# A change to a kernel

A Trainium2 kernel in Tile. Each change is traced through the code before it is run; then its result is given, and at the end why.

## The inputs

From the reference program:

~~~python
D_MODEL = 1024
BATCH = 1
SEQ = 512
DEPTH = 1
HG_HEADS = 4
HG_HD = 128
HG_WIDTH = HG_HEADS * HG_HD
HG_CHUNK = 64
NSA_HEADS = 8
NSA_KV_HEADS = 2
NSA_HD = 64
NSA_GROUP = NSA_HEADS // NSA_KV_HEADS
NSA_WIDTH = NSA_HEADS * NSA_HD
NSA_KV_WIDTH = NSA_KV_HEADS * NSA_HD
N_BRANCH = 3
CMP_BLOCK = 32
CMP_STRIDE = 16
CMP_HIDDEN = 256
SLC_BLOCK = 64
SLC_TOPK = 16
SLC_Q_CHUNK = 64
WIN = 512
WIN_Q_BLOCK = 128
MIX_WIDTH = HG_WIDTH + NSA_WIDTH
ROPE_DIM = NSA_HD // 4
ROPE_THETA = 500000.0
D_FF = 2816
CONV_W = 3
EPS = 1e-6
NEG = -1e30
IN_SIZES = [HG_WIDTH] * 4 + [NSA_WIDTH] + [NSA_KV_WIDTH] * 6 + [N_BRANCH * NSA_HEADS]
IN_COLS = sum(IN_SIZES)
kernel_name = "hymba_hgrn2_nsa_convffn_adaln"
_drawn_inputs = setup_inputs
def setup_inputs(seed: int = 0) -> dict:
    key = jax.random.key(seed)
    ks = jax.random.split(key, 24)
    f32 = jnp.float32
    def nrm(k, shape, s):
        return jax.random.normal(k, shape, f32) * s
    return {
        "x": nrm(ks[0], (BATCH, SEQ, D_MODEL), 1.0),
        "c": nrm(ks[1], (BATCH, D_MODEL), 1.0),
        "positions": (jnp.arange(SEQ, dtype=jnp.int32)[None]
                      + jax.random.randint(ks[2], (BATCH, 1), 0, 4096, dtype=jnp.int32)),
        "w_ada": nrm(ks[3], (DEPTH, D_MODEL, 6 * D_MODEL), D_MODEL ** -0.5),
        "b_ada": nrm(ks[4], (DEPTH, 6 * D_MODEL), 0.02),
        "norm1_g": 1.0 + nrm(ks[5], (DEPTH, D_MODEL), 0.02),
        "w_in": nrm(ks[6], (DEPTH, D_MODEL, IN_COLS), D_MODEL ** -0.5),
        "lb_logits": nrm(ks[7], (DEPTH + 1, HG_WIDTH), 1.0),
        "hg_norm_g": 1.0 + nrm(ks[8], (DEPTH, HG_HD), 0.02),
        "q_norm_g": 1.0 + nrm(ks[9], (DEPTH, NSA_HD), 0.02),
        "k_norm_g": 1.0 + nrm(ks[10], (DEPTH, N_BRANCH, NSA_HD), 0.02),
        "pe_cmp": nrm(ks[11], (DEPTH, 2, CMP_BLOCK, NSA_HD), 0.02),
        "w_cmp1": nrm(ks[12], (DEPTH, 2, CMP_BLOCK * NSA_HD, CMP_HIDDEN), (CMP_BLOCK * NSA_HD) ** -0.5),
        "w_cmp2": nrm(ks[13], (DEPTH, 2, CMP_HIDDEN, NSA_HD), CMP_HIDDEN ** -0.5),
        "w_out": nrm(ks[14], (DEPTH, MIX_WIDTH, D_MODEL), MIX_WIDTH ** -0.5),
        "norm2_g": 1.0 + nrm(ks[15], (DEPTH, D_MODEL), 0.02),
        "w_up": nrm(ks[16], (DEPTH, D_MODEL, 2 * D_FF), D_MODEL ** -0.5),
        "conv_w": nrm(ks[17], (DEPTH, CONV_W, 2 * D_FF), CONV_W ** -0.5),
        "conv_b": nrm(ks[18], (DEPTH, 2 * D_FF), 0.02),
        "w_down": nrm(ks[19], (DEPTH, D_FF, D_MODEL), D_FF ** -0.5),
    }
def setup_inputs(seed=0):
    import zlib
    import numpy as np
    out = dict(_drawn_inputs(seed))
    spreads = {}
    factors = {'norm1_g': 6.484,
     'hg_norm_g': 8.0,
     'q_norm_g': 8.0,
     'k_norm_g': 8.0,
     'pe_cmp': 64.0,
     'norm2_g': 17.031,
     'conv_b': 19.956}
    for name, (base, spread) in spreads.items():
        noise = np.random.default_rng([zlib.crc32(name.encode()), seed]).standard_normal(out[name].shape)
        drawn = base * np.exp(spread * noise) if base else spread * noise
        out[name] = __import__('jax').numpy.asarray(drawn.astype(out[name].dtype))
    for name, factor in factors.items():
        out[name] = (out[name] * factor).astype(out[name].dtype)
    return out
~~~

## The kernel

This version passes the check below. Parts that the changes do not touch are left out, as marked.

~~~python
from contextlib import ExitStack
import numpy as np
import concourse.bass as bass
import concourse.tile as tile
from concourse import mybir
from concourse._compat import with_exitstack
F32 = mybir.dt.float32
F32R = mybir.dt.float32r
BF16 = mybir.dt.bfloat16
I32 = mybir.dt.int32
U8 = mybir.dt.uint8
AF = mybir.ActivationFunctionType
ALU = mybir.AluOpType
AX = mybir.AxisListType
PSUM = bass.MemoryType.PSUM
P = 128
T = 512
NT = T // P
D = 1024
KT = D // P
FF = 2816
NFF = FF // P
EPS = 1e-6
NEG = -1e30
HD = 64
NCMP = 31
WARM = 8
WARM2 = 8
NPE = 3
AHD = 3
WARM3 = 8
WARM4 = 6
PGP = 0
FLU = 1
FO = 1
FP1 = 4
FP3 = 6
LAG = 4
AN = 70
DN = 28
L1N = 46
L0N = 19
ADN = 44
LEVELS = (1, 2, 4, 8, 16, 32, 64)
C_IDENT = 0
C_LMASK = 128
C_CMASK = C_LMASK + sum(P // n for n in LEVELS)
C_CAUS = C_CMASK + NT * 32
C_BLK = C_CAUS + P
C_INV = C_BLK + 4
C_ANY = C_INV + 8
C_COLS = C_ANY + NT
ROPE_INV = [1.0, 0.1939227432012558, 0.03760603070259094, 0.007292664609849453,
# ... lines 54 to 74 left out
def hybrid_layer_kernel(ctx: ExitStack, tc: tile.TileContext, d: dict, out: bass.AP, dbg=None):
    nc = tc.nc
    ve, sc, gp, pe, sp = nc.vector, nc.scalar, nc.gpsimd, nc.tensor, nc.sync
    cst = ctx.enter_context(tc.tile_pool(name="cst", bufs=1))
    gran = ctx.enter_context(tc.tile_pool(name="gran", bufs=32))
    wp = ctx.enter_context(tc.tile_pool(name="wp", bufs=2))
    tp = ctx.enter_context(tc.tile_pool(name="tp", bufs=2))
    sm = ctx.enter_context(tc.tile_pool(name="sm", bufs=4))
    psum = ctx.enter_context(tc.tile_pool(name="psum", bufs=8, space=PSUM))
    ctx.enter_context(tc.manual_schedule())
    uid = [0]
    def nm(s):
        uid[0] += 1
        return f"{s}_{uid[0]}"
    def G(shape, dt=F32, s="g"):
        return gran.tile([P] + list(shape), dt, tag="g", name=nm(s))
    def PS(s="ps"):
        return psum.tile([P, 512], F32, tag="b", name=nm(s))
    def TMP(shape, dt=F32, tag="tmp"):
        n = 1
        for a in shape[1:]:
            n *= a
        if n > 256:
            return tp.tile(shape, dt, tag="t2", name=nm(tag), bufs=8)
        return tp.tile(shape, dt, tag="t1", name=nm(tag), bufs=4)
    def SM(shape, tag, dt=F32):
        return sm.tile(shape, dt, tag=tag, name=nm(tag))
    def f32(ap):
        return ap.bitcast(F32)
    def split(hi, lo, src, eng=None):
        sc.copy(hi, src)
        (eng or ve).tensor_tensor(lo, src, f32(hi), ALU.subtract)
    def mm3(o, ah, al, bh, bl, start, stop):
        pe.matmul(o, ah, bh, start=start, stop=False, skip_group_check=True)
        pe.matmul(o, ah, bl, start=False, stop=False, skip_group_check=True)
        pe.matmul(o, al, bh, start=False, stop=stop, skip_group_check=True)
    def dump(name, ap):
        if dbg is not None:
            o = nc.dram_tensor("dbg_" + name, ap.shape, F32, kind="ExternalOutput").ap()
            sp.dma_start(o, f32(ap))
            dbg.append(name)
    def emit(*streams):
        st = [[0, max(n, 1), g] for g, n in streams]
        while st:
            e = min(st, key=lambda e: e[0] / e[1])
            e[0] += 1
            try:
                next(e[2])
            except StopIteration:
                st.remove(e)
    def chain(*gens):
        for g in gens:
            yield from g
# ... lines 128 to 135 left out
    def load(name, shape, *pieces):
        return name, shape, pieces
    def cols256(name, view, col, k0=0, nk=KT):
        return load(name, [nk, 256], (slice(None), view[:, k0:k0 + nk, col:col + 256]))
    loads = [load("q0", [4, 512], (slice(None), win_view[:, 0:4, 2048:2560])),
             load("q4", [4, 512], (slice(None), win_view[:, 4:8, 2048:2560])),
             cols256("ks", win_view, 2816), cols256("kw", win_view, 3072)]
    for k0 in (0, 4):
        loads.append(load(f"a{k0}", [4, 280], ((slice(None), slice(None), slice(0, 256)),
                                               win_view[:, k0:k0 + 4, 2560:2816]),
                          ((slice(None), slice(None), slice(256, 280)), win_view[:, k0:k0 + 4, 3328:3352])))
    loads += [cols256("hq0", win_view, 0), cols256("hf1", win_view, 768), cols256("hq1", win_view, 256)]
    hv_view = win_view[:, :, 1024:1536].rearrange("p k (h j e) -> p k h j e", h=2, j=2)
    for p in range(2):
        loads += [load(f"w1{m}", [2, 4, 256], *[((slice(None), b), w1_view[:, b, 4 * m:4 * m + 4, :])
                                                for b in range(2)]) for m in (2 * p, 2 * p + 1)]
        loads.append(load(f"hv{'eo'[p]}", [KT, 256], *[((slice(None), slice(None), slice(P * h, P * h + P)),
                                                      hv_view[:, :, h, p]) for h in range(2)]))
    loads += [cols256(f"hg{p}", win_view, 1536 + 256 * p) for p in range(2)]
    for c in range(2):
        loads += [load(f"{n}{c}", [4, 512], (slice(None), wo_view[:, k0:k0 + 4, 512 * c:512 * c + 512]))
                  for n, k0 in (("on", 4), ("oh", 0))]
    for f in range(NFF):
        loads.append(load(f"up{f}", [2, KT, P], *[((slice(None), s), wu_view[:, :, s * FF + f * P:s * FF + (f + 1) * P])
                                                  for s in range(2)]))
    for half in range(2):
        for k0 in range(0, NFF, 4):
            nk = min(4, NFF - k0)
            loads.append(load(f"dn{half}_{k0}", [nk, 512],
                              (slice(None), wd_view[:, k0:k0 + nk, half * 512:half * 512 + 512])))
    issued = []
    def issue():
        if len(issued) < len(loads):
            name, shape, pieces = loads[len(issued)]
            raw = wp.tile([P] + shape, F32, tag="raw", name=nm("raw"))
            for sl, src in pieces:
                sp.dma_start(raw[sl], src)
            issued.append(raw)
    taken = [0]
    def take(name):
        i = taken[0]
        assert loads[i][0] == name, (loads[i][0], name)
        while len(issued) < min(i + 2, len(loads)):
            issue()
        taken[0] += 1
        return issued[i]
    def parts(raw, eng=None, g=False):
        if g:
            hi, lo = (G(list(raw.shape)[1:], F32R, s="wg") for _ in range(2))
        else:
            hi = wp.tile(list(raw.shape), F32R, tag="whi", name=nm("whi"))
            lo = wp.tile(list(raw.shape), F32R, tag="wlo", name=nm("wlo"))
        split(hi, lo, raw, eng)
        return hi, lo
    ahead = []
    def piece(g=False):
        name, _, _ = loads[taken[0] - 1] if ahead_raw else loads[taken[0]]
        if not ahead_raw:
            raw = take(name)
# ... lines 195 to 198 left out
            elif raw.shape[1] == 4 and raw.shape[2] == 256:
                ahead_raw.append(raw)
            else:
                n = raw.shape[1] // 2 if raw.shape[2] == 256 else 2
                ahead_raw.extend(raw[:, a:a + n] for a in range(0, raw.shape[1], n))
        second = name.startswith("up") and len(ahead_raw) == 1
        ahead.append(parts(ahead_raw.pop(0), gp if second and PGP else None, g))
    ahead_raw = []
    def next_parts(more=True, g=False):
        if not ahead:
            piece(g)
        w = ahead.pop(0)
        if more:
            piece()
        return w
    crow = cst.tile([8, P], F32, name="crow")
    sp.dma_start(crow, d["c"].rearrange("b (k p) -> (b k) p", p=P))
    cb = cst.tile([P, C_COLS], F32, name="cb")
# ... lines 217 to 219 left out
    vrow = cst.tile([72, P], F32, name="vrow")
# ... lines 221 to 226 left out
    def load_ada():
        k = len(ada)
        r = []
        for half in range(2):
            t = G([4, 2, P], s="ada")
            for e in range(2):
                sp.dma_start(t[:, :, e], ada_first[:, 4 * half:4 * half + 4, e, k * P:(k + 1) * P])
            r.append(t)
        ada.append(r)
# ... lines 236 to 242 left out
    def load_qf():
        k = len(raw_q)
        if k % 4 == 0:
            t = wp.tile([P, 4, 512], F32, tag="raw", name=nm("raw"))
            issued.append(t)
            raw_f.append(G([4, 256], s="rawf"))
        sp.dma_start(issued[k // 4][:, k % 4], win_view[:, k, 2048:2560])
        raw_q.append(issued[k // 4][:, k % 4])
        if k % 2 == 0:
            sp.dma_start(raw_f[-1][:, k % 4:k % 4 + 2], win_view[:, k:k + 2, 512:768])
# ... lines 253 to 257 left out
    posi = cst.tile([P, NT], I32, name="posi")
    sp.dma_start(posi, d["positions"].rearrange("b (i p) -> p (b i)", p=P))
    gains = cst.tile([P, 4, HD], F32, name="gains")
    sp.dma_start(gains[:, 0], d["q_norm_g"][0].partition_broadcast(P))
    sp.dma_start(gains[:, 1:4], d["k_norm_g"][0].partition_broadcast(P))
    hgg = cst.tile([P, 1], F32, name="hgg")
    sp.dma_start(hgg, d["hg_norm_g"].rearrange("b e -> e b"))
    ones = cst.tile([P, P], F32, name="ones")
# ... lines 266 to 271 left out
    mhalf = cst.tile([P, 16], F32, name="mhalf")
# ... lines 273 to 275 left out
    csig = cst.tile([P, 8], F32, name="csig")
    sc.activation(csig, vps[:, 0:8], AF.Tanh, scale=0.5)
    cs = cst.tile([P, 8], F32, name="cs")
    ve.scalar_tensor_tensor(cs, csig, 1.0, vps[:, 0:8], ALU.add, ALU.mult)
    ve.tensor_scalar(cs, cs, 0.5, None, ALU.mult)
    cs32 = cst.tile([P, KT, 32], F32, name="cs32")
    ve.tensor_copy(cs32, cs.unsqueeze(2).to_broadcast([P, KT, 32]))
    sel = cst.tile([P, 1], F32, name="sel")
# ... lines 284 to 291 left out
    vt = cst.tile([P, 72], F32, name="vt")
    ve.tensor_copy(vt, vps[:, 8:80])
    bsc1 = cst.tile([P, 8], F32, name="bsc1")
    ve.tensor_scalar(bsc1, vt[:, 8:16], 1.0, None, ALU.add)
    ss1 = cst.tile([P, NT], F32, name="ss1")
    rs1 = cst.tile([P, NT], F32, name="rs1")
    def rstd(o, s, scale, eps):
        n = s.shape[-1]
        ve.tensor_scalar(o, s, scale, eps, ALU.mult, ALU.add)
        gp.tensor_tensor(o, o, mhalf[:, 0:n], ALU.pow)
    xnT = [G([2, T], s="xnT") for _ in range(4)]
    def xn_flip(i):
        for half in range(2):
            ps = PS()
            for k in range(4):
                kk = half * 4 + k
                pe.transpose(ps[:, k * P:(k + 1) * P], xs[i][:, kk * P:(kk + 1) * P], ident)
            for e in range(2):
                src = ps[:, e * 256:e * 256 + 256].rearrange("p (k t) -> p k t", k=2)
                (sc.copy if e else ve.tensor_copy)(xnT[2 * half + e][:, :, i * P:(i + 1) * P], src)
    a1 = cst.tile([P, 8], F32, name="a1")
    sh1 = cst.tile([P, 8], F32, name="sh1")
    hT = []
    def ada_row(k):
        c0 = k % 2 * 256
        for j in range(KT):
            g = 32 * (j % 4)
            pe.matmul(rows[g:g + 32, c0:c0 + 256], cs32[:, j],
                      ada[k][j // 4][:, j % 4].rearrange("p e c -> p (e c)"),
                      start=(j < 4), stop=(j >= 4), skip_group_check=True)
        t = TMP([P, 256], tag="row")
        sc.copy(t, rows[:, c0:c0 + 256])
        return t
    def ada_col(k, t):
        adc = adcs[0][:, 2 * k:2 * k + 2]
        for e in range(2):
            pe.matmul(adc[:, e:e + 1], t[:, e * P:e * P + P], sel, start=True, stop=True)
        return adc
    def h_tile(k, adc):
        ve.tensor_tensor(sh1[:, k:k + 1], adc[:, 0:1], vt[:, k:k + 1], ALU.add)
        ve.scalar_tensor_tensor(a1[:, k:k + 1], adc[:, 1:2], bsc1[:, k:k + 1], vt[:, 48 + k:49 + k],
                                ALU.add, ALU.mult)
        h = G([2, T], F32R, s="hT")
        xk = xnT[k // 2][:, k % 2]
        sc.activation(xk, xk, AF.Identity, bias=sh1[:, k:k + 1], scale=a1[:, k:k + 1])
        sc.copy(h[:, 0], xk)
        ve.tensor_tensor(h[:, 1], xk, f32(h[:, 0]), ALU.subtract)
        hT.append(h)
    identr = cst.tile([P, P], F32R, name="identr")
    onesr = cst.tile([P, P], F32R, name="onesr")
    identb = cst.tile([P, P], BF16, name="identb")
    causb = cst.tile([P, P], BF16, name="causb")
    bsc2 = cst.tile([P, 8], F32, name="bsc2")
    lbv = cst.tile([P, 4], F32, name="lbv")
    fc1 = cst.tile([P, 4], F32, name="fc1")
    fc2 = cst.tile([P, 4], F32, name="fc2")
    fc2n = cst.tile([P, 4], F32, name="fc2n")
    def gate_tables():
        gp.tensor_copy(identb, ident)
        gp.tensor_copy(causb, cb[:, C_CAUS:C_CAUS + P])
        sc.copy(identr, ident)
        sc.copy(onesr, ones)
        ve.tensor_scalar(bsc2, vt[:, 32:40], 1.0, None, ALU.add)
        ve.tensor_tensor(lbv, vt[:, 64:68], vt[:, 68:72], ALU.subtract)
        sc.activation(lbv, lbv, AF.Tanh, scale=0.5)
        ve.tensor_scalar(fc1, lbv, 0.25, 0.75, ALU.mult, ALU.add)
        ve.tensor_scalar(fc2, lbv, -0.25, 0.25, ALU.mult, ALU.add)
        ve.tensor_scalar(fc2n, fc2, -1.0, None, ALU.mult)
    sn = cst.tile([P, NT, 8], F32, name="sn")
    co = cst.tile([P, NT, 8], F32, name="co")
    ctab = G([NT, 4, HD], s="ctab")
    stab = cst.tile([P, NT, 4, 16], F32, name="stab")
    ang = cst.tile([P, NT, 8], F32, name="ang")
    def all_tables():
        yield
        gate_tables()
        yield
        gp.tensor_scalar(hgg, hgg, 0.5, None, ALU.mult)
        gp.tensor_scalar(gains[:, 0], gains[:, 0], HD ** -0.5, None, ALU.mult)
        sc.copy(ctab, gains.unsqueeze(1).to_broadcast([P, NT, 4, HD]))
        posf = cst.tile([P, NT], F32, name="posf")
# ... lines 373 to 375 left out
        rnd = cst.tile([P, NT, 8], F32, name="rnd")
        MAGIC = 12582912.0
# ... lines 378 to 394 left out
        sc.activation(sn, ang, AF.Sin)
        sc.activation(co, ang, AF.Sin, scale=0.5)
        ve.tensor_tensor(co, co, co, ALU.mult)
        ve.tensor_scalar(co, co, -2.0, 1.0, ALU.mult, ALU.add)
# ... lines 399 to 401 left out
        for hf in range(2):
            gn = gains[:, :, 8 * hf:8 * hf + 8].unsqueeze(1).to_broadcast(full)
            og = gains[:, :, 8 - 8 * hf:16 - 8 * hf].unsqueeze(1).to_broadcast(full)
            gp.tensor_tensor(ctab[:, :, :, 8 * hf:8 * hf + 8], gn, cbc, ALU.mult)
            gp.tensor_tensor(stab[:, :, :, 8 * hf:8 * hf + 8], og, sbc, ALU.mult)
        gp.tensor_scalar(stab[:, :, :, 0:8], stab[:, :, :, 0:8], -1.0, None, ALU.mult)
    tables = all_tables()
    def first_weights(k):
        w = G([2, 512], F32R, s="wq")
        split(w[:, 0], w[:, 1], raw_q[k])
        return w
    def first_gates(k):
        if k % 2 == 0:
            wf[0] = G([2, 2, 256], F32R, s="wf")
            split(wf[0][:, 0], wf[0][:, 1], raw_f[k // 4][:, k % 4:k % 4 + 2])
        return wf[0]
    def warm_up(n):
        for _ in range(n):
            pe.matmul(warm, wrm[:, 0:P], wrm, start=True, stop=True)
# ... lines 421 to 425 left out
    for i in range(NT):
        sq = TMP([P, D], BF16, tag="sq")
        sc.activation(sq, xs[i], AF.Square, accum_out=ss1[:, i:i + 1])
        rstd(rs1[:, i:i + 1], ss1[:, i:i + 1], 1.0 / D, EPS)
        if i:
# ... lines 431 to 442 left out
    for k in range(KT):
# ... lines 444 to 458 left out
        for i in range(NT):
            sl = slice(i * P, (i + 1) * P)
            if k == 0 and i == 1:
                row = ada_row(k + 1)
            if k + 1 < KT and i == (1 if k else 2):
                h_tile(k + 1, ada_col(k + 1, row))
                next(tables, None)
            mm3(accq[i], h[:, 0, sl], h[:, 1, sl], w[:, 0], w[:, 1], k == 0, k == KT - 1)
        for j in range(2):
            sl = slice(j * P, (j + 1) * P)
            mm3(accf[j], wfk[:, 0, k % 2, sl], wfk[:, 1, k % 2, sl], h[:, 0], h[:, 1], k == 0, k == KT - 1)
        if k + 1 < KT:
            w, wfk = wn, wfn
    def proj_tok(res, more=True):
        a = [PS("pt") for _ in range(2)]
        for r in range(2):
            hi, lo = next_parts(more or r == 0)
            for i in range(NT):
                sl = slice(i * P, (i + 1) * P)
                o = a[i // 2][:, i % 2 * 256:i % 2 * 256 + 256]
                for kk in range(4):
# ... lines 480 to 485 left out
    def proj_T(res, more=True):
        for j in range(2):
            a = PS("pT")
            hi, lo = next_parts(more or j == 0)
            for k in range(KT):
                mm3(a, hi[:, k], lo[:, k], hT[k][:, 0], hT[k][:, 1], k == 0, k == KT - 1)
                if k % 2 == 1:
                    if k == KT - 1:
                        res(j, a)
                    yield
    pend = [None, None, None]
    def prep(u):
# ... lines 498 to 527 left out
        if u is not None:
            ss = SM([P, t, g], "hss")
            ve.tensor_reduce(ss, sq, AX.X, ALU.add)
            r = SM([P, t, g], "hrs")
            rstd(r.rearrange("p t g -> p (t g)"), ss.rearrange("p t g -> p (t g)"), 1.0 / HD, EPS)
            cur = [u, r]
        pend[:] = [cur, n1, n2]
    def preps(*units):
        for u in units:
            prep(u)
            yield
    HG = [[None] * 3 for _ in range(2)]
    def hg_forget(pr, j, a):
        h = 2 * pr + j
        if j == 0:
            HG[pr][0] = G([2, T], s="hgT")
            HG[pr][1] = G([2, T], s="hgK")
        th = TMP([P, T])
        sc.activation(th, a, AF.Tanh, scale=0.5)
        ve.tensor_scalar(HG[pr][0][:, j], th, fc2[:, h:h + 1], fc1[:, h:h + 1], ALU.mult, ALU.add)
        k, t3 = (z.rearrange("p (i t) -> p i t", i=NT) for z in (HG[pr][1][:, j], th))
        ve.tensor_scalar(k[:, :, ::1 - 2 * j], t3, fc2n[:, h:h + 1], fc2[:, h:h + 1], ALU.mult, ALU.add)
    def hg_query(pr, j, a):
        if j == 0:
            HG[pr][2] = G([2, T], s="hgQ")
        th = TMP([P, T])
        sc.activation(th, a, AF.Tanh, scale=0.5)
        ve.scalar_tensor_tensor(HG[pr][2][:, j], th, 1.0, a, ALU.add, ALU.mult)
    def forgets():
        for j in range(2):
            hg_forget(0, j, accf[j])
        yield
    QS = []
    def q_unit(i):
        def split_q(n):
            qr = n[2][:, 0, :, 0]
            qhl = G([8, 2, HD], F32R, s="qhl")
            split(qhl[:, :, 0, :], qhl[:, :, 1, :], qr)
            n.append(qhl)
        def flip_q(n):
            qs = G([8, P], F32R, s="qs")
            for half in range(2):
                ps = PS()
                for h in range(4):
                    pe.matmul(ps[:, h * P:(h + 1) * P], n[3][:, half * 4 + h].rearrange("p a e -> p (a e)"),
                              identr, start=True, stop=True)
                sc.copy(qs[:, half * 4:half * 4 + 4], ps.rearrange("p (h t) -> p h t", h=4))
            QS.append(qs)
        return accq[i].rearrange("p (a h e) -> p a h e", a=1, e=HD), i, 0, 1, split_q, flip_q
    KK = {}
    VV = G([NT, 2, 2, HD], s="VV")
    kva = {}
    def kv_unit(b, hb):
        a = kva[b, hb].rearrange("p (i kv g e) -> p i kv g e", i=2, kv=2, g=2)
        def copy_v(n):
            sc.copy(VV[:, 2 * hb:2 * hb + 2, b], a[:, :, 1])
            if not KK:
                for g in range(2):
                    for e in range(2):
                        KK[g, e] = G([NT, 2, P], F32R, s="KK")
        def flip_k(n):
            kd = n[2]
            ps = PS()
            for g in range(2):
                for t in range(2):
                    pe.transpose(ps[:, (2 * g + t) * P:(2 * g + t + 1) * P],
                                 kd[:, t, g].rearrange("p a e -> p (a e)"), ident)
            sl = slice(2 * hb, 2 * hb + 2)
            for g in range(2):
                split(KK[g, 0][:, sl, b], KK[g, 1][:, sl, b],
                      ps[:, g * 256:g * 256 + 256].rearrange("p (t n) -> p t n", t=2))
        return a[:, :, 0], 2 * hb, 2 + b, 2, copy_v, flip_k
    gates = cst.tile([P, NT, 24], F32, name="gates")
    kv2 = G([2, 2, 256], s="kv2")
    acca = []
    def proj_a():
        acca.extend(PS("acca") for _ in range(NT))
        for a in range(0, KT, 2):
            hi, lo = next_parts()
            for b in range(2):
                k = a + b
                for i in range(NT):
                    sl = slice(i * P, (i + 1) * P)
                    mm3(acca[i][:, 0:280], hT[k][:, 0, sl], hT[k][:, 1, sl], hi[:, b], lo[:, b],
                        k == 0, k == KT - 1)
                yield
    def a_unit(i):
        def copy_vg(n):
            th = SM([P, 24], "gth")
            sc.activation(th, acca[i][:, 256:280], AF.Tanh, scale=0.5)
            ve.tensor_scalar(gates[:, i], th, 0.5, 0.5, ALU.mult, ALU.add)
            vd = TMP([P, 2, 2, HD], tag="vd")
            sc.copy(vd, acca[i][:, P:2 * P].rearrange("p (g e) -> p g e", e=HD).unsqueeze(2)
                    .to_broadcast([P, 2, 2, HD]))
            n.append(vd)
        def flip_kv(n):
            ps = PS()
            for b in range(2):
                for g in range(2):
                    q = b * 2 + g
                    src = n[3][:, g] if b else n[2][:, 0, g]
                    pe.transpose(ps[:, q * P:(q + 1) * P], src.rearrange("p a e -> p (a e)"), ident)
            pv = ps.rearrange("p (q u two) -> p q u two", q=4, two=2)
            kv = kv2.rearrange("p b g u -> p (b g) u")
            sc.copy(kv[0:64, :, i * 64:(i + 1) * 64], pv[0:64, :, :, 0])
            sc.copy(kv[64:128, :, i * 64:(i + 1) * 64], pv[64:128, :, :, 1])
        return acca[i][:, 0:P].rearrange("p (a g e) -> p a g e", a=1, e=HD), i, 1, 2, copy_vg, flip_kv
    def put(dct, key):
        def f(hb, a):
            dct[key, hb] = a
        return f
# ... lines 639 to 646 left out
    pet = cst.tile([P, 32], F32, name="pet")
    KC = cst.tile([P, 2, 2, 32], F32R, name="KC")
    BD = cst.tile([P, 2, 4, HD], F32, name="BD")
    FL = []
    cps = []
    def cmp_flat():
        ps = PS()
        pe.transpose(ps[:, 0:32], perow, ident[0:32, 0:32])
        ve.tensor_copy(pet, ps[:, 0:32])
        for b in range(2):
            f = G([16, 2, 32], s="flat")
            gp.memset(f[:, :, :, 31:32], 0.0)
            for g in range(2):
                for m2 in range(2):
                    src = kv2[:, b, g, 8 * m2:8 * m2 + 248].rearrange("p (n m) -> p m n", m=8)
                    (gp if g else ve).tensor_tensor(f[:, 8 * m2:8 * m2 + 8, g, 0:31], src,
                                                    pet[:, b * 16 + 8 * m2:b * 16 + 8 * m2 + 8].unsqueeze(2)
                                                    .to_broadcast([P, 8, 31]), ALU.add)
            FL.append(f)
        cps.append(PS("cps"))
    def cmp_hidden(mq):
        w1 = take(f"w1{mq}")
        for m in range(4):
            for b in range(2):
                mm = 4 * mq + m
                pe.matmul(cps[0][64 * b:64 * b + 64, 0:256], FL[b][:, mm].rearrange("p g n -> p (g n)"),
                          w1[:, b, m], start=(mm == 0), stop=(mm == 15))
            yield
    def cmp_out():
        cth = TMP([P, 256], tag="cth")
        sc.activation(cth, cps[0][:, 0:256], AF.Tanh, scale=0.5)
        chs = TMP([P, 256], tag="chs")
        ve.scalar_tensor_tensor(chs, cth, 1.0, cps[0][:, 0:256], ALU.add, ALU.mult)
        yield
        ps = PS()
        for k in range(2):
            pe.transpose(ps[:, k * P:(k + 1) * P], chs[:, k * P:(k + 1) * P], ident)
        chT = TMP([P, 2, 64], tag="chT")
        chV = TMP([P, 2, 2, 4, 32], tag="chV")
        pv = ps[:, 0:256].rearrange("p (k b g n) -> p k b g n", k=2, b=2, g=2)
        ve.tensor_scalar(chT.rearrange("p k (g n) -> p k g n", g=2), pv[:, :, 0], 0.5, None, ALU.mult)
        for k in range(2):
            for g in range(2):
                ve.tensor_scalar(chV[:, k, g], pv[:, k, 1, g].unsqueeze(1).to_broadcast([P, 4, 32]), 0.5,
                                 None, ALU.mult)
        yield
        ps = PS()
        for k in range(2):
            pe.matmul(ps[:, 0:64], w2[:, k, 0:2].rearrange("p a e -> p (a e)"), chT[:, k], start=(k == 0),
                      stop=(k == 1))
        for g in range(2):
            o = ps[:, 64 + g * HD:64 + (g + 1) * HD]
            for k in range(2):
                pe.matmul(o, chV[:, k, g].rearrange("p r n -> p (r n)"), w2[:, k, 2],
                          start=(k == 0), stop=(k == 1))
        split(KC[:, :, 0], KC[:, :, 1], ps[:, 0:64].rearrange("p (g n) -> p g n", g=2))
        for g in range(2):
            ve.tensor_tensor(BD[:, g], ps[:, 64 + g * HD:64 + (g + 1) * HD].unsqueeze(1).to_broadcast([P, 4, HD]),
                             cb[:, C_BLK:C_BLK + 4].unsqueeze(2).to_broadcast([P, 4, HD]), ALU.mult)
        yield
    mixN = [None] * NT
    oTs = {}
    even = [None]
    def attn_units():
        us = []
        for i in range(NT):
            for h in range(0, 8, 2):
                us += [(i, h + a, bs) for bs in (((0, 1),) if i < 2 else ((0,), (1,))) for a in range(2)]
            if i:
                us += [(j, None, None) for j in ((0, 1) if i == 1 else (i,))]
        return us
    def cmp_scores(i):
        ps = PS("S")
        for h in range(8):
            g = h // 4
            pe.matmul(ps[:, h * 64:h * 64 + 64], QS[i][:, h], KC[:, g], start=True, stop=True)
        pv = ps.rearrange("p (h e n) -> p h e n", h=8, e=2)
        s3 = TMP([P, 8, 32], tag="sc3")
        ve.tensor_tensor(s3, pv[:, :, 0],
                         cb[:, C_CMASK + 32 * i:C_CMASK + 32 * i + 32].unsqueeze(1)
                         .to_broadcast([P, 8, 32]), ALU.add)
        ve.tensor_tensor(s3, pv[:, :, 1], s3, ALU.add)
        mx = SM([P, 8], "cmx")
        ve.tensor_reduce(mx, s3, AX.X, ALU.max)
        ve.tensor_tensor(s3, s3, mx.unsqueeze(2).to_broadcast([P, 8, 32]), ALU.subtract)
        sc.activation(s3, s3, AF.Exp)
        return s3
    def cmp_norm(i, s3):
        su = SM([P, 8], "csu")
        ve.tensor_reduce(su, s3, AX.X, ALU.add)
        ve.reciprocal(su, su)
        gv = gates[:, i].rearrange("p (h b) -> p h b", b=3)
        ve.scalar_tensor_tensor(su, su, cb[:, C_ANY + i:C_ANY + i + 1], gv[:, :, 0], ALU.mult, ALU.mult)
        ve.tensor_tensor(s3, s3, su.unsqueeze(2).to_broadcast([P, 8, 32]), ALU.mult)
    def scores(u):
        i, h, bs = u
        if h is None:
            return cmp_scores(i)
        g, W, n = h // 4, (i + 1) * P, len(bs)
        ps = PS("S")
        o = ps[:, 0:n * W].rearrange("p (b j t) -> p j b t", b=n, t=P)
        bsl = slice(bs[0], bs[0] + n)
        pe.matmul(o, QS[i][:, h], KK[g, 0][:, 0:i + 1, bsl], start=True, stop=False)
        pe.matmul(o, QS[i][:, h], KK[g, 1][:, 0:i + 1, bsl], start=False, stop=False)
        pe.matmul(o[:, i], identb, causb.unsqueeze(1).to_broadcast([P, n, P]), start=False, stop=True)
        mx = SM([P, 2], "mx")
        ve.tensor_reduce(mx[:, 0:n], ps[:, 0:n * W].rearrange("p (b w) -> p b w", b=n), AX.X, ALU.max,
                         negate=True)
        pt = TMP([P, 512], tag="pt")
        su = SM([P, 2], "su")
        for e in range(n):
            sl = slice(e * W, (e + 1) * W)
            sc.activation(pt[:, sl], ps[:, sl], AF.Exp, bias=mx[:, e:e + 1], accum_out=su[:, e:e + 1])
        return pt, su
    def weigh(u, st):
        i, h, bs = u
        if h is None:
            cmp_norm(i, st)
            return st
        pt, su = st
        W, n = (i + 1) * P, len(bs)
        gv = gates[:, i].rearrange("p (h b) -> p h b", b=3)
        ve.reciprocal(su[:, 0:n], su[:, 0:n])
        ve.tensor_tensor(su[:, 0:n], su[:, 0:n], gv[:, h, 1 + bs[0]:1 + bs[0] + n], ALU.mult)
        for e, b in enumerate(bs):
            sl = slice(e * W, (e + 1) * W)
            if b:
                sc.activation(pt[:, sl], pt[:, sl], AF.Copy, scale=su[:, e:e + 1])
            else:
                ve.tensor_scalar(pt[:, sl], pt[:, sl], su[:, e:e + 1], None, ALU.mult)
        return pt
    def flip(u, pt):
        i, h, bs = u
        ps = PS("F")
        n = 2 if h is None else len(bs) * (i + 1)
        src = pt.rearrange("p h n -> p (h n)") if h is None else pt
        for j in range(n):
            pe.transpose(ps[:, j * P:(j + 1) * P], src[:, j * P:(j + 1) * P], ident)
        pT = TMP([P, n * P], tag="pT")
        sc.copy(pT, ps[:, 0:n * P])
        return pT
    def values(u, pT):
        i, h, bs = u
        if h is None:
            for pr in range(4):
                g = pr // 2
                pe.matmul(oTs[i][:, pr],
                          BD[:, g, 2 * (pr % 2):2 * (pr % 2) + 2].rearrange("p a e -> p (a e)"),
                          pT[:, g * P:(g + 1) * P], start=False, stop=(pr == 3), skip_group_check=True)
            m = G([2, 4, P], F32R, s="mixN")
            split(m[:, 0], m[:, 1], oTs[i])
            mixN[i] = m
            return
        if h % 2 == 0:
            even[0] = pT
            return
        if h == 1 and bs[0] == 0:
            oTs[i] = PS("oT").rearrange("p (h t) -> p h t", h=4)
        g = h // 4
        for e, b in enumerate(bs):
            for j in range(i + 1):
                q = e * (i + 1) + j
                for r, src in ((0, even[0]), (64, pT)):
                    pe.matmul(oTs[i][r:r + 64, h // 2], VV[:, j, b, g], src[:, q * P:(q + 1) * P],
                              start=(h == 1 and b == 0 and j == 0), stop=False, skip_group_check=True)
    def attention():
        us = attn_units()
        n = len(us)
        st = {}
        for s in range(n + LAG + 1):
            if s < n:
                st[s] = scores(us[s])
            if 0 <= s - 1 < n:
                st[s - 1] = weigh(us[s - 1], st[s - 1])
            yield
            if 0 <= s - LAG < n:
                st[s - LAG] = flip(us[s - LAG], st[s - LAG])
            yield
            if 0 <= s - LAG - 1:
                values(us[s - LAG - 1], st.pop(s - LAG - 1))
    A1 = [None]
    def early_keys(KS, L):
        e = TMP([P, T], tag="hgE")
        (ps_, _), (js, _) = KS.ap[0], KS.ap[1]
        sc.copy(e.rearrange("p (n j l) -> p j n l", j=2, l=L),
                bass.AP(KS.tensor, KS.offset, [(ps_, P), (js + L, 2), (2 * L, T // (2 * L)), (1, L)]))
        return e
    def hg_levels(pr, res):
        TT, KS, QP = HG[pr]
        AD = G([2, NT, P], s="hgA")
        for j in range(2):
            ps = PS("lev")
            for i in range(NT):
                sl = slice(i * P, (i + 1) * P)
                pe.matmul(ps[:, sl], KS[:, j, sl], QP[:, j, sl], start=True, stop=True)
            yield
            ve.tensor_tensor(AD[:, j], ps.rearrange("p (i t) -> p i t", i=NT),
                             ident[:, ::1 - 2 * j].unsqueeze(1).to_broadcast([P, NT, P]), ALU.mult)
        (gp if pr else ve).tensor_tensor(QP, QP, TT, ALU.mult)
        tot = TT
        E = early_keys(KS, 1)
        yield
        yield
        yield
        L = 1
        while L < T:
            nb = T // (2 * L)
            qv, kv = (z.rearrange("p j (n two l) -> p j n two l", two=2, l=L) for z in (QP, KS))
            tv = tot[:, :, 0:2 * nb].rearrange("p j (n two) -> p j n two", two=2)
            if L < P:
                m0 = sum(512 // n for n in LEVELS if n < L)
                ps = PS("lev")
                pv = ps.rearrange("p (j i n l) -> p j i n l", j=2, i=NT, l=L)
                qt = QP.rearrange("p j (i n two l) -> p j i n two l", i=NT, two=2, l=L)
                for i in range(NT):
                    pe.matmul(pv[:, :, i], E[:, i * P:(i + 1) * P], qt[:, :, i, :, 1], start=True, stop=True)
                ve.tensor_tensor(kv[:, 0, :, 0], kv[:, 0, :, 0],
                                 tv[:, 0, :, 1].unsqueeze(2).to_broadcast([P, nb, L]), ALU.mult)
                k1 = KS[:, 1].rearrange("p (i n two l) -> p i n two l", i=NT, two=2, l=L)[:, :, :, 1]
                ve.tensor_tensor(k1, k1, tv[:, 1, :, 1].rearrange("p (i n) -> p i n", i=NT)[:, :, ::-1]
                                 .unsqueeze(3).to_broadcast([P, NT, 64 // L, L]), ALU.mult)
                if 2 * L < P:
                    E = early_keys(KS, 2 * L)
                yield
                ve.copy_predicated(AD.rearrange("p j i (n two l) -> p (j i n) two l", two=2, l=L)[:, :, 1],
                                   mask[:, m0:m0 + 512 // L].unsqueeze(2).to_broadcast([P, 512 // L, L]),
                                   ps.rearrange("p (n l) -> p n l", l=L))
            elif L == P:
                if A1[0] is None:
                    A1[0] = G([2, 2, 2, P], s="hgA1")
                ps = PS("lev")
                for j in range(2):
                    for a in range(2):
                        q = (j * 2 + a) * P
                        pe.matmul(ps[:, q:q + P], KS[:, j, 2 * a * P:(2 * a + 1) * P],
                                  QP[:, j, (2 * a + 1) * P:(2 * a + 2) * P], start=True, stop=True)
                yield
                sc.copy(A1[0][:, pr], ps.rearrange("p (j a t) -> p j a t", j=2, a=2))
                ve.tensor_tensor(kv[:, :, :, 0, :], kv[:, :, :, 0, :],
                                 tv[:, :, :, 1].unsqueeze(3).to_broadcast([P, 2, nb, L]), ALU.mult)
            else:
                A2 = G([2, 2, 2, P], s="hgA2")
                for j in range(2):
                    ps = PS("lev")
                    for a in range(2):
                        pe.matmul(ps[:, a * 256:a * 256 + 256], KS[:, j, a * P:(a + 1) * P],
                                  QP[:, j, 256:512], start=True, stop=True)
                    yield
                    sc.copy(A2[:, j], ps.rearrange("p (a i t) -> p a i t", a=2, i=2))
                res.extend([AD, A1[0][:, pr], A2])
            if 2 * L < T:
                ve.tensor_tensor(qv[:, :, :, 1, :], qv[:, :, :, 1, :],
                                 tv[:, :, :, 0].unsqueeze(3).to_broadcast([P, 2, nb, L]), ALU.mult)
                yield
                nt = TMP([P, 2, 256] if nb > 128 else [P, 2, 128], tag="hgtot")
                ve.tensor_tensor(nt[:, :, 0:nb], tv[:, :, :, 0], tv[:, :, :, 1], ALU.mult)
                tot = nt
# ... lines 904 to 906 left out
    HV = [None] * 2
    HGT = [None] * 2
    def hg_value_out(hb, a):
        if hb == 0:
            HV[0] = G([NT, 256], s="hv")
        sc.copy(HV[0][:, 2 * hb:2 * hb + 2], a.rearrange("p (i c) -> p i c", i=2))
    def hg_value_odd():
        vts = []
        def out(h, a):
            v = TMP([P, NT, P], tag="hvT")
            sc.copy(v, a.rearrange("p (i t) -> p i t", i=NT)[:, :, ::-1])
            vts.append((h, v))
        def flip_out():
            h, v = vts.pop()
            if h == 0:
                HV[1] = G([NT, 256], s="hv")
            ps = PS()
            for i in range(NT):
                pe.transpose(ps[:, i * P:(i + 1) * P], v[:, i], ident)
            sc.copy(HV[1][:, :, h * P:(h + 1) * P], ps.rearrange("p (i c) -> p i c", i=NT))
        for _ in proj_T(out):
            yield
            if vts:
                flip_out()
    def hg_gate_out(pr):
        def f(hb, a):
            if hb == 0:
                HGT[pr] = G([NT, 256], s="hgt")
            th = TMP([P, T])
            sc.activation(th, a, AF.Tanh, scale=0.5)
            ve.scalar_tensor_tensor(HGT[pr][:, 2 * hb:2 * hb + 2].rearrange("p i c -> p (i c)"), th, 1.0, a,
                                    ALU.add, ALU.mult)
        return f
# ... lines 940 to 942 left out
    def hg_mix(i):
        ps = PS("hgo")
        for h in range(4):
# ... lines 946 to 950 left out
            if i >= 2:
                blocks += [(0, A2[:, j, 0, i - 2]), (1, A2[:, j, 1, i - 2])]
            for n, (b, a) in enumerate(blocks):
                pe.matmul(ps[:, h * P:(h + 1) * P], a, HV[j][:, b, h // 2 * P:h // 2 * P + P],
                          start=(n == 0), stop=(n == len(blocks) - 1))
        sq = TMP([P, 512], tag="sqh")
        sc.activation(sq, ps, AF.Square)
        s = SM([P, 8], "hss")
        ve.tensor_reduce(s[:, 0:4], sq.rearrange("p (h e) -> p h e", h=4), AX.X, ALU.add)
        r = SM([P, 8], "hrs")
        rstd(r[:, 0:4], s[:, 0:4], 1.0 / P, 4.0 * EPS)
        on = TMP([P, 4, P], tag="on")
        ve.tensor_tensor(on, ps.rearrange("p (h e) -> p h e", h=4),
                         r[:, 0:4].unsqueeze(2).to_broadcast([P, 4, P]), ALU.mult)
        for pr in range(2):
            ve.tensor_tensor(on[:, 2 * pr:2 * pr + 2], on[:, 2 * pr:2 * pr + 2],
                             HGT[pr][:, i].rearrange("p (h e) -> p h e", h=2), ALU.mult)
        ons[i] = on
    def hg_flip(i):
        on = ons.pop(i)
        ps = PS()
        for h in range(4):
            pe.transpose(ps[:, h * P:(h + 1) * P], on[:, h], ident)
        m = G([2, 4, P], F32R, s="mixH")
        pv = ps.rearrange("p (h t) -> p h t", h=4)
        sc.activation(m[:, 0], pv, AF.Copy, scale=hgg)
        ve.scalar_tensor_tensor(m[:, 1], pv, hgg, f32(m[:, 0]), ALU.mult, ALU.subtract)
        mixH[i] = m
    def ada_quarter(s, q):
        raw = wp.tile([P, KT, 256], F32, tag="aw", name=nm("aw"), bufs=1)
        sp.dma_start(raw, ada_view[:, :, s * D + q * 256:s * D + q * 256 + 256])
        yield
        yield
        yield
        ps = PS("rows")
        for j in range(KT):
            g = 32 * (j % 4)
            pe.matmul(ps[g:g + 32, 0:256], cs32[:, j], raw[:, j], start=(j < 4), stop=(j >= 4),
                      skip_group_check=True)
        return raw, ps[:, 0:256]
    def ada_rows(s, res):
        for q in range(4):
            raw, sums = yield from ada_quarter(s, q)
            sl = slice(q * 256, q * 256 + 256)
            hl = TMP([P, 2, 256], F32R, tag="rhl")
            hi, lo = hl[:, 0], hl[:, 1]
            sc.activation(hi, sums, AF.Copy, scale=1.0 / 32)
            ve.scalar_tensor_tensor(lo, sums, 1.0 / 32, f32(hi), ALU.mult, ALU.subtract)
            yield
            yield
# ... lines 1001 to 1004 left out
            yield
    def ada_cols(s, dst, bias, gain=None):
        for q in range(4):
            raw, sums = yield from ada_quarter(s, q)
            sc.activation(raw[:, 0], sums, AF.Copy, scale=1.0 / 32)
            yield
            yield
            ps = PS()
            for k in range(2):
                pe.matmul(ps[:, k:k + 1], raw[:, 0, k * P:(k + 1) * P], ones[:, 0:1], start=True, stop=True)
            sl = slice(2 * q, 2 * q + 2)
            ve.tensor_tensor(dst[:, sl], ps[:, 0:2], bias[:, sl], ALU.add)
            if gain is not None:
                ve.tensor_tensor(dst[:, sl], dst[:, sl], gain[:, sl], ALU.mult)
            yield
    def ada_last(s, res):
        aw = wp.tile([P, 4, 512], F32, tag="aw", name=nm("aw"), bufs=1)
        sums = []
        for q in range(2):
            acc = aw[:, 2 + q]
            c0 = s * D + q * 512
            gp.memset(acc, 0.0)
            sp.dma_start(acc[0:1], d["b_ada"][:, c0:c0 + 512])
            for k in range(KT):
                raw = aw[:, k % 2]
                sp.dma_start(raw, ada_view[:, k, c0:c0 + 512])
                gp.tensor_tensor(raw, raw, cs[:, k:k + 1].to_broadcast([P, 512]), ALU.mult)
                gp.tensor_tensor(acc, acc, raw, ALU.add)
                yield
            hi = TMP([P, 512], F32R, tag="rhi")
# ... lines 1035 to 1045 left out
    KN, KH = (4, 5, 6, 7), (0, 1, 2, 3)
    def out_weights(name, c, k0):
        raw = take(f"{name}{c}")
        for e in (0, 2):
            hi = G([2, 512], F32R, s="woh")
            lo = G([2, 512], F32R, s="wol")
            split(hi, lo, raw[:, e:e + 2])
            for b in range(2):
                wo[c, k0 + e + b] = hi[:, b], lo[:, b]
    def out_mm(i, c, ks):
        if (i, c) not in ohs:
            ohs[i, c] = PS("oh")
        for k in ks:
            m = (mixN if k > 3 else mixH)[i]
            mm3(ohs[i, c], m[:, 0, k % 4], m[:, 1, k % 4], *wo[c, k], k == KN[0], k == KH[-1])
    a2 = cst.tile([P, 8], F32, name="a2")
    sh2 = cst.tile([P, 8], F32, name="sh2")
# ... lines 1063 to 1065 left out
    def late():
        for _ in range(4):
            yield
        out_weights("on", 0, 4)
        yield
    def part(g, n):
        for _ in range(n):
            if next(g, g) is g:
                return
            yield
# ... lines 1076 to 1094 left out
    ss2 = cst.tile([P, NT, 2], F32, name="ss2")
    rs2 = cst.tile([P, NT], F32, name="rs2")
    hxs = {}
    def out_sum(i, half):
        cols = slice(half * 512, half * 512 + 512)
        tt = TMP([P, T])
        ve.tensor_tensor(tt, ohs.pop((i, half)), gt1[:, cols], ALU.mult)
        ve.tensor_tensor(x1[i][:, cols], x1[i][:, cols], tt, ALU.add)
        sq = TMP([P, T], tag="sq")
        sc.activation(sq, x1[i][:, cols], AF.Square, accum_out=ss2[:, i, half:half + 1])
    def out_norm(i):
        ve.tensor_tensor(ss2[:, i, 0:1], ss2[:, i, 0:1], ss2[:, i, 1:2], ALU.add)
        rstd(rs2[:, i:i + 1], ss2[:, i, 0:1], 1.0 / D, EPS)
    def out_scale(i):
        hxs[i] = G([D], s="hx")
        for h in range(2):
            sl = slice(512 * h, 512 * h + 512)
            ve.tensor_scalar(hxs[i][:, sl], x1[i][:, sl], rs2[:, i:i + 1], None, ALU.mult)
    hps = {}
    def h2_flip(i):
        hx = hxs.pop(i)
        for half in range(2):
            hps[half] = PS()
            for k in range(4):
                kk = half * 4 + k
                pe.transpose(hps[half][:, k * P:(k + 1) * P], hx[:, kk * P:(kk + 1) * P], ident)
    h2t = {}
    def h2_scale(half):
        t = h2t[half] = TMP([P, 4, P], tag="h2t")
        for k in range(4):
            kk = half * 4 + k
            pk = hps[half][:, k * P:(k + 1) * P]
            if half:
                ve.tensor_scalar(t[:, k], pk, a2[:, kk:kk + 1], sh2[:, kk:kk + 1], ALU.mult, ALU.add)
            else:
                sc.activation(t[:, k], pk, AF.Identity, bias=sh2[:, kk:kk + 1], scale=a2[:, kk:kk + 1])
    def h2_split(i):
        if not h2T:
            h2T.extend((G([2, T], F32R, s="h2h"), G([2, T], F32R, s="h2l")) for _ in range(KT // 2))
        sl = slice(i * P, (i + 1) * P)
        for q, (hi, lo) in enumerate(h2T):
            split(hi[:, :, sl], lo[:, :, sl], h2t[q // 2][:, q % 2 * 2:q % 2 * 2 + 2])
    cv = cst.tile([P, 176], F32, name="cv")
    crws = []
    def conv_load():
        cw = d["conv_w"].rearrange("b j (k p) -> (b j k) p", p=P)
        for r in range(2):
            crw = TMP([88, P], tag="crow")
            if r == 0:
                sp.dma_start(crw, cw[0:88])
            else:
                sp.dma_start(crw[0:44], cw[88:132])
                sp.dma_start(crw[44:88], d["conv_b"].rearrange("b (k p) -> (b k) p", p=P))
            crws.append(crw)
    def conv_weights():
        for r, crw in enumerate(crws):
            ps = PS()
            pe.transpose(ps[:, 0:88], crw, ident[0:88, 0:88])
            ve.tensor_copy(cv[:, r * 88:(r + 1) * 88], ps[:, 0:88])
# ... lines 1154 to 1183 left out
    wts = {}
    def up_mm(st, sl, ks=range(KT)):
        if st not in us:
            us[st] = PS("u")
            if st not in wts:
                wts[st] = next_parts()
        hi, lo = wts[st]
        for k in ks:
            mm3(us[st][:, sl], hi[:, k], lo[:, k], h2T[k // 2][0][:, k % 2, sl], h2T[k // 2][1][:, k % 2, sl], k == 0,
                k == KT - 1)
    def up_post(st):
        f, s = divmod(st, 2)
        u = us.pop(st)
        c = s * NFF + f
        y = TMP([P, T], tag="y")
        sc.activation(y, u, AF.Identity, bias=cv[:, 132 + c:133 + c], scale=cv[:, 88 + c:89 + c])
        ve.scalar_tensor_tensor(y[:, 1:], u[:, :T - 1], cv[:, 44 + c:45 + c], y[:, 1:], ALU.mult, ALU.add)
        ve.scalar_tensor_tensor(y[:, 2:], u[:, :T - 2], cv[:, c:c + 1], y[:, 2:], ALU.mult, ALU.add)
# ... lines 1202 to 1204 left out
        else:
            gp.tensor_tensor(ys[0], ys[0], y, ALU.mult)
            if f < NFF - 2:
                g = G([2, T], F32R, s="gT")
                g = (g[:, 0], g[:, 1])
            elif f < NFF - 1:
                g = wp.tile([P, 4, T], F32R, tag="aw", name=nm("g20"), bufs=1)
                g = (g[:, 0], g[:, 1])
            else:
                g = (TMP([P, T], F32R, tag="ghi"), TMP([P, T], F32R, tag="glo"))
            split(g[0], g[1], ys[0])
            gT.append(g)
    gt2 = wp.tile([P, D], F32, tag="xin", name="gt2", bufs=1)
    ada2 = ada_last(5, gt2)
    lo_half, hi_half, full = slice(0, 256), slice(256, 512), slice(0, 512)
    nst = 2 * NFF
    for i in range(NT):
# ... lines 1222 to 1246 left out
    up_post(0)
    for st in range(3, nst):
        up_mm(st, full)
        up_post(st - 2)
        next(ada2, None)
    steps = []
# ... lines 1253 to 1257 left out
    accs = None
    for n, (half, k0, a) in enumerate(steps):
        if k0 + a == 0:
            accs = [PS("dn") for _ in range(NT)]
# ... lines 1262 to 1264 left out
        last = k0 + a + 2 == NFF
        order = [(i, b) for i in range(NT) for b in range(2)] if last else [(i, b) for b in range(2) for i in range(NT)]
        for i, b in order:
            k = k0 + a + b
            sl = slice(i * P, (i + 1) * P)
            mm3(accs[i], gT[k][0][:, sl], gT[k][1][:, sl], hi[:, b], lo[:, b], k == 0, k == NFF - 1)
            if last and b == 1:
                cols = slice(half * 512, half * 512 + 512)
                t = TMP([P, T])
                ve.tensor_tensor(t, accs[i], gt2[:, cols], ALU.mult)
                ve.tensor_tensor(t, t, x1[i][:, cols], ALU.add)
                sp.dma_start(out_view[:, i, cols], t)
_INS = ["x", "c", "positions", "w_ada", "b_ada", "norm1_g", "w_in", "lb_logits", "hg_norm_g", "q_norm_g",
        "k_norm_g", "pe_cmp", "w_cmp1", "w_cmp2", "w_out", "norm2_g", "w_up", "conv_w", "conv_b", "w_down"]
def kernel(**inputs):
# ... lines 1280 to 1283 left out
    for name in _INS + ["consts"]:
        a = shape_constants() if name == "consts" else np.ascontiguousarray(inputs[name])
        arrays[f"in_{name}"] = a
        d[name] = nc.dram_tensor(f"in_{name}", a.shape, mybir.dt.from_np(a.dtype), kind="ExternalInput").ap()
    out = nc.dram_tensor("out_x", (1, T, D), F32, kind="ExternalOutput").ap()
# ... lines 1289 to 1293 left out
~~~

## The check

Each version is built for the chip and then run in the instruction-level simulator with its race detector on. The run must end, and the outputs must be finite and agree with the reference within bounds. A version can fail by a data race, a semaphore race, a deadlock, NaN or inf, wrong values, a read of memory that it has not written, or a refusal by the build. The simulator fills memory that was never written with NaN and refuses most reads of bytes that still belong to an earlier tile. Tile gives a tile its slot at its first write; tiles of one tag take their slots in the order in which the code first writes them, while other ready work may be reordered; a deadlock over slots is found when the kernel is built.

## Change 1, to the kernel above

~~~diff
--- before.py
+++ after.py
@@ -706,7 +706,7 @@
         yield
     mixN = [None] * NT
     oTs = {}
-    even = [None]
+    even, first, sums = [None], [None], [None]
     def attn_units():
         us = []
         for i in range(NT):
@@ -753,28 +753,34 @@
         ve.tensor_reduce(mx[:, 0:n], ps[:, 0:n * W].rearrange("p (b w) -> p b w", b=n), AX.X, ALU.max,
                          negate=True)
         pt = TMP([P, 512], tag="pt")
-        su = SM([P, 2], "su")
+        if h % 2 == 0:
+            sums[0] = SM([P, 2, 2], "su")
+        su = sums[0]
         for e in range(n):
             sl = slice(e * W, (e + 1) * W)
-            sc.activation(pt[:, sl], ps[:, sl], AF.Exp, bias=mx[:, e:e + 1], accum_out=su[:, e:e + 1])
-        return pt, su
+            sc.activation(pt[:, sl], ps[:, sl], AF.Exp, bias=mx[:, e:e + 1], accum_out=su[:, h % 2, e:e + 1])
+        return pt
     def weigh(u, st):
         i, h, bs = u
         if h is None:
             cmp_norm(i, st)
             return st
-        pt, su = st
+        if h % 2 == 0:
+            first[0] = st
+            return st
+        su = sums[0]
         W, n = (i + 1) * P, len(bs)
         gv = gates[:, i].rearrange("p (h b) -> p h b", b=3)
-        ve.reciprocal(su[:, 0:n], su[:, 0:n])
-        ve.tensor_tensor(su[:, 0:n], su[:, 0:n], gv[:, h, 1 + bs[0]:1 + bs[0] + n], ALU.mult)
-        for e, b in enumerate(bs):
-            sl = slice(e * W, (e + 1) * W)
-            if b:
-                sc.activation(pt[:, sl], pt[:, sl], AF.Copy, scale=su[:, e:e + 1])
-            else:
-                ve.tensor_scalar(pt[:, sl], pt[:, sl], su[:, e:e + 1], None, ALU.mult)
-        return pt
+        ve.reciprocal(su[:, :, 0:n], su[:, :, 0:n])
+        ve.tensor_tensor(su[:, :, 0:n], su[:, :, 0:n], gv[:, h - 1:h + 1, 1 + bs[0]:1 + bs[0] + n], ALU.mult)
+        for a, pt in enumerate((first[0], st)):
+            for e, b in enumerate(bs):
+                sl = slice(e * W, (e + 1) * W)
+                if b:
+                    sc.activation(pt[:, sl], pt[:, sl], AF.Copy, scale=su[:, a, e:e + 1])
+                else:
+                    ve.tensor_scalar(pt[:, sl], pt[:, sl], su[:, a, e:e + 1], None, ALU.mult)
+        return st
     def flip(u, pt):
         i, h, bs = u
         ps = PS("F")
@@ -842,7 +848,7 @@
             yield
             ve.tensor_tensor(AD[:, j], ps.rearrange("p (i t) -> p i t", i=NT),
                              ident[:, ::1 - 2 * j].unsqueeze(1).to_broadcast([P, NT, P]), ALU.mult)
-        (gp if pr else ve).tensor_tensor(QP, QP, TT, ALU.mult)
+        ve.tensor_tensor(QP, QP, TT, ALU.mult)
         tot = TT
         E = early_keys(KS, 1)
         yield
~~~

### Trace

1. The diff, hunk by hunk.
- Hunk 1: adds the Python holders `first` and `sums` beside `even`; no buffer.
- Hunk 2a, `scores`: `su` becomes one `[P, 2, 2]` tile of tag "su" (pool `sm`, bufs=4) per even head. The odd head writes `su[:, 1]` of the tile in `sums[0]`. Only `pt` is returned.
- Hunk 2b, `weigh`: an even head stores its `pt` in `first[0]`. An odd head reads `sums[0]`, runs the reciprocal and gate multiply on both rows, and scales both `pt` tiles (tag "t2").
- Hunk 3, `hg_levels`: `QP *= TT` for pr=1 moves from GpSimd to VectorE.

2. Order of units. For i<2 the list holds `(i, h+a, (0,1))` for a=0,1. For i≥2 each h gives (h,(0,)), (h+1,(0,)), (h,(1,)), (h+1,(1,)). The indices are:
- u0..u7: i=0, h=0..7, n=2, W=128.
- u8..u15: i=1, n=2, W=256.
- u16, u17: (0,None,None), (1,None,None).
- u18..u33: i=2; u34: (2,None,None).
- u35..u50: i=3; u51: (3,None,None).

Even and odd heads are adjacent and share `bs`, so the pairing itself is right.

3. Which tile does `sums[0]` name when an odd head is weighed? `attention` traces, inside one step s:
`st[s] = scores(us[s])`, then `st[s - 1] = weigh(us[s - 1], st[s - 1])`.
`scores` of the next unit comes before `weigh` of the previous one. The old code carried `su` inside `st[s]`; the new code reads the shared holder at weigh time.
- s=0: scores(u0, h=0) sets `sums[0]` = A and writes A[:,0,0], A[:,0,1].
- s=1: scores(u1, h=1) writes A[:,1,0:2]. weigh(u0) sets `first[0]` = pt0.
- s=2: scores(u2, h=2) is even, so `sums[0] = SM([P, 2, 2], "su")` = B. It writes B[:,0,0:2] only. Then weigh(u1) executes `su = sums[0]` and gets B, not A.

A is complete and is never read.

4. What does weigh(u1) read from B? `ve.reciprocal(su[:, :, 0:n], su[:, :, 0:n])` with n=2 covers all four floats per partition. Row 0 was written by the two Exp activations of h=2. Row 1 is written by `accum_out=su[:, h % 2, e:e + 1]` of h=3, which is traced at s=3, after this reciprocal. No memset or other writer of a "su" tile exists in the printed code. In trace order the h=3 write is a write after this read, so Tile orders it behind the reciprocal, never ahead. B[:,1,0:2], 8 bytes per partition, is read with no writer under the name B.

5. What lies in those bytes? B is the second tile of tag "su" with four slots. A's last access is the s=1 write, and it has no reader.
- If B lands on A's released slot, or on bytes that another tile used earlier, row 1 still belongs to an earlier tile and the simulator refuses the read.
- If B lands on bytes nothing has touched, row 1 holds the NaN fill. If the simulator let these reads pass, the reciprocal would keep NaN, and `su[:, 1, e:e+1]` would scale pt1 to NaN, which would flow through `flip`, `values` and `mixN[0]` to the output.

The printed code shows "su" allocated only in `scores`; the slot choice is not visible from it. Either way the first event is a read of unwritten memory.

6. Later trips.
- s=4: scores(u4) makes C; weigh(u3) reads C row 1 unwritten. s=6 makes D, the same for u5.
- s=8: scores(u8, i=1, h=0) makes E, the fifth "su" tile, so with four slots it must sit on a reused slot by now at the latest. weigh(u7) reads E[:,1,0:2], whose bytes were last written or left under an earlier tile. If the slot is A's, row 1 holds A's h=1 sums, and this is exactly the refused read of an earlier tile's bytes. B, C and D had row 1 written under their own names too (in-place reciprocal, odd-head sums), so any reused slot gives the same refusal.
- s=16: scores(u16) returns from `cmp_scores` without touching `sums`, so weigh(u15) gets the right tile. However, its row 0 was already inverted and gated in place by weigh(u13) at s=14, so h=6 gets a twice-processed factor.
- Middle trip, s=20: scores(u20, h=0, bs=(1,)) makes a new tile and writes [:,0,0:1]; weigh(u19) reads [:, :, 0:1], row 1 unwritten again.
- Last: weigh(u50) at s=51 follows cmp unit u51, with the right tile and the same double inversion of row 0.

Wrong values are thus also certain, but they surface only at the final comparison.

7. Does the delayed scaling of the even `pt` precede its flip? pt0 is now scaled at s=2 rather than s=1. `flip(us[s - LAG])` with `LAG = 4` reads pt0 at s=4. The scale is traced earlier, in place on the same tile object that `st[0]` holds, so Tile orders it. At cmp boundaries an even unit is always followed by its odd partner; `first[0]` is set at s=k+1 and consumed at k+2, before the next even weigh at k+3.

8. Slots and deadlock. `pt` lives from scores to flip as before, so the "t2" count of 8 sees the same lifetimes. "su" tiles are half as many. Each lives over two steps: written at s, read by weigh at s, written at s+1. Four slots cover that. The dependency chain is ACT(h=2 Exp) → DVE reciprocal → ACT Copy scale → ACT(h=3 Exp), all in trace order, with no cycle. The tile grows from 8 to 16 bytes per partition, a growth too small to sum.

9. Operand legality. `gv[:, h - 1:h + 1, 1 + bs[0]:1 + bs[0] + n]` is [P,2,n]; for h=7 it gives heads 6:8 and columns 1:3, inside [8,3]. It matches `su[:, :, 0:n]`. `su[:, a, e:e + 1]` and the `accum_out` slice are [P,1] fp32 in SBUF. Both tensor inputs start at partition 0, so the differing-quadrant hang of the Trainium skill's page "VectorE: DVE Perf Modes" does not arise.

10. Hunk 3. `QP` and `TT` are `G([2, T])` fp32 SBUF tiles starting at partition 0, legal on VectorE. The multiply follows the `AD` writes on that engine, and the matmuls reading `QP` are ordered before it by Tile's tracking of the tile. `early_keys` reads `KS` only. The result is numerically the same product. The tail of `hg_levels` and the lines that emit `attention` are left out.

11. Weighing. The fault of steps 3 and 4 is certain on every schedule, since it is fixed at trace time: the reciprocal in weigh(u1) reads row 1 of a tile that has had only row 0 written. The build has no evident ground to refuse, though a builder check on the partial read or on the unread tile A cannot be seen. On fresh slots the read may pass as NaN, which would show in the output or on the way. A reused slot, at s=8 at the latest, gives a refused read of an earlier tile's bytes before the run ends. Wrong values rank last. The forecast is a failure by a read of unwritten or stale memory, with NaN as the next most likely report.

Verdict before the run: it reads memory that it has not written, or goes out of bounds (chance of passing: 1 in 100).

### Result

The version read memory that it had not written, or went out of bounds.

~~~text
RuntimeError: Attempt to read data for sbuf tensor su_256_1544 (id: 252) accessed memory that's partially uninitialized
~~~

## Trying a fix

Steps 3 and 4 found it: `su_256_1544` carries the tag that only `scores` allocates, and "partially uninitialized" fits B with row 1 unwritten. The repair must hand each unit its own tile through `st`, because `sums[0]` has moved on before the odd head is weighed.

~~~diff
--- before.py
+++ after.py
@@ -760,5 +760,5 @@
             sl = slice(e * W, (e + 1) * W)
             sc.activation(pt[:, sl], ps[:, sl], AF.Exp, bias=mx[:, e:e + 1], accum_out=su[:, h % 2, e:e + 1])
-        return pt
+        return pt, su
     def weigh(u, st):
         i, h, bs = u
@@ -766,13 +766,13 @@
             cmp_norm(i, st)
             return st
+        pt, su = st
         if h % 2 == 0:
-            first[0] = st
-            return st
-        su = sums[0]
+            first[0] = pt
+            return pt
         W, n = (i + 1) * P, len(bs)
         gv = gates[:, i].rearrange("p (h b) -> p h b", b=3)
         ve.reciprocal(su[:, :, 0:n], su[:, :, 0:n])
         ve.tensor_tensor(su[:, :, 0:n], su[:, :, 0:n], gv[:, h - 1:h + 1, 1 + bs[0]:1 + bs[0] + n], ALU.mult)
-        for a, pt in enumerate((first[0], st)):
+        for a, pt in enumerate((first[0], pt)):
             for e, b in enumerate(bs):
                 sl = slice(e * W, (e + 1) * W)
@@ -781,5 +781,5 @@
                 else:
                     ve.tensor_scalar(pt[:, sl], pt[:, sl], su[:, a, e:e + 1], None, ALU.mult)
-        return st
+        return pt
     def flip(u, pt):
         i, h, bs = u
~~~

Each odd head now reads the tile whose rows its own pair wrote, so the reciprocal finds every float written and each row is inverted once. A "su" tile lives from the even head's scores to the weigh two steps later, when at most the next one has been started, well inside four slots. The even `pt` is still scaled two steps before its flip, so "t2" lifetimes are unchanged. Hunk 3 hides only a small risk behind left-out lines. Chance of passing: 93 in 100.

The patched version passed the check.

The passing run confirms that each odd head finds its own tile whole. The patch cures the fault and gives up neither the paired weighing nor hunk 3, which was not tested alone; the patched version was not run on a chip. "must hand each unit its own tile" is too strong: tracing `weigh` before `scores` would also bind it.

## Why change 1 failed

The rule is Python's binding at trace time: `su = sums[0]` takes whatever tile the holder names when `weigh` is traced, and Tile can order only accesses to that tile. The original was protected by `return pt, su`, which carried each unit's tile in `st`.

A chip would be harmed too (not run): for most pairs the code scales the even head by a factor made from the next pair's even-head sum and the odd head by one made from stale bytes, on any schedule; a pair followed by a compressed-branch unit gets its own tile, but with row 0 inverted twice.

The trace in hindsight. The forecast was right, and steps 3 and 4 decided it. One detail of step 8 is false: not every "su" tile lives over two steps, since a tile made by the last pair before a compressed-branch unit (at s=14, for one) is read again at s+2, as step 6 itself shows. Nor is every tile read by `weigh` at s: A is never read, as step 3 says, and neither are the tiles made at s=18 and s=35, where the unit weighed is a compressed-branch one. Step 4's "No memset or other writer" passes over the reciprocal and the gate multiply, which write the tile in place, though neither writes row 1 before the read at fault. None of this affects the verdict. The result settles part of the doubts of steps 5 and 11: the build did not refuse, and the run ended at the read of a partly written "su" tile. Step 8's claim on the "t2" count rested partly on interleaved streams whose `emit` lines are left out; the patched version keeps the same lifetimes and passed.

To carry over. When a change in a software-pipelined Python loop replaces a value passed through per-unit state by a shared holder such as `sums[0]`, run the loop by hand and note which tile the holder names at the moment of each read. A producer stage traced earlier in the same step may already have rebound it.
